# A change to a kernel

A Trainium2 kernel in raw Bass. Each change is traced through the code before it is run; then its result is given, and at the end why.

## The inputs

From the reference program:

~~~python
D_MODEL = 1024
BATCH = 1
SEQ = 1024
DEPTH = 1
DEC_BATCH = 1
DEC_SEQ = 512
PAST_LEN = 128
HEAD_DIM = 64
NA_HEADS = 8
WG_HEADS = 8
WG_KV_HEADS = 2
WG_GROUP = WG_HEADS // WG_KV_HEADS
NA_WIDTH = NA_HEADS * HEAD_DIM
WG_WIDTH = WG_HEADS * HEAD_DIM
WG_KV_WIDTH = WG_KV_HEADS * HEAD_DIM
MIX_WIDTH = NA_WIDTH + WG_WIDTH
IN_WIDTH = 3 * NA_WIDTH + WG_WIDTH + 2 * WG_KV_WIDTH
D_FF = -(-8 * D_MODEL // (3 * 256)) * 256
GRID_W = 64
NA_WIN_ROWS = 8
NA_WIN_COLS = 16
N_META = 16
WINDOW = 128
BLOCK = 128
T5_BUCKETS = 32
T5_MAX_DIST = 128
EPS = 1e-6
NEG_INF = -1e30
SPLITS = (NA_WIDTH, 2 * NA_WIDTH, 3 * NA_WIDTH, 3 * NA_WIDTH + WG_WIDTH,
          3 * NA_WIDTH + WG_WIDTH + WG_KV_WIDTH)
kernel_name = "hybrid_na_swa_encoder"
_drawn_inputs = setup_inputs
def setup_inputs(seed: int = 0) -> dict:
    key = jax.random.key(seed)
    ks = jax.random.split(key, 20)
    f32 = jnp.float32
    def nrm(k, shape, scale):
        return jax.random.normal(k, shape, f32) * scale
    def gain(k, shape):
        return 1.0 + 0.02 * jax.random.normal(k, shape, f32)
    return {
        "x_prompt": nrm(ks[0], (BATCH, SEQ, D_MODEL), 1.0),
        "x_sample": nrm(ks[1], (DEC_BATCH, DEC_SEQ, D_MODEL), 1.0),
        "meta_tokens": nrm(ks[2], (N_META, D_MODEL), 1.0),
        "t5_table": nrm(ks[3], (T5_BUCKETS, WG_HEADS), 0.1),
        "norm1_g": gain(ks[4], (DEPTH, D_MODEL)),
        "w_in": nrm(ks[5], (DEPTH, D_MODEL, IN_WIDTH), D_MODEL ** -0.5),
        "qn_a_g": gain(ks[6], (DEPTH, HEAD_DIM)),
        "kn_a_g": gain(ks[7], (DEPTH, HEAD_DIM)),
        "rpb_a": nrm(ks[8], (DEPTH, NA_HEADS, 2 * NA_WIN_ROWS - 1, 2 * NA_WIN_COLS - 1), 0.1),
        "qn_b_g": gain(ks[9], (DEPTH, HEAD_DIM)),
        "kn_b_g": gain(ks[10], (DEPTH, HEAD_DIM)),
        "sink_b": nrm(ks[11], (DEPTH, WG_HEADS), 0.5),
        "outn_a_g": gain(ks[12], (DEPTH, NA_WIDTH)),
        "outn_b_g": gain(ks[13], (DEPTH, WG_WIDTH)),
        "w_out": nrm(ks[14], (DEPTH, MIX_WIDTH, D_MODEL), MIX_WIDTH ** -0.5),
        "norm2_g": gain(ks[15], (DEPTH, D_MODEL)),
        "w_gate": nrm(ks[16], (DEPTH, D_MODEL, D_FF), D_MODEL ** -0.5),
        "w_up": nrm(ks[17], (DEPTH, D_MODEL, D_FF), D_MODEL ** -0.5),
        "w_down": nrm(ks[18], (DEPTH, D_FF, D_MODEL), D_FF ** -0.5),
    }
def setup_inputs(seed=0):
    import zlib
    import numpy as np
    out = dict(_drawn_inputs(seed))
    spreads = {}
    factors = {'qn_a_g': 4.822,
     'kn_a_g': 5.285,
     'qn_b_g': 4.968,
     'kn_b_g': 4.933,
     'sink_b': 8.0,
     'outn_a_g': 15.765,
     'outn_b_g': 15.586,
     'norm2_g': 5.117,
     't5_table': 3.443,
     'rpb_a': 3.094}
    for name, (base, spread) in spreads.items():
        noise = np.random.default_rng([zlib.crc32(name.encode()), seed]).standard_normal(out[name].shape)
        drawn = base * np.exp(spread * noise) if base else spread * noise
        out[name] = __import__('jax').numpy.asarray(drawn.astype(out[name].dtype))
    for name, factor in factors.items():
        out[name] = (out[name] * factor).astype(out[name].dtype)
    return out
~~~

## The kernel

This version passes the check below. Parts that the changes do not touch are left out, as marked.

~~~python
from contextlib import ExitStack
import numpy as np
import concourse.bass as bass
from concourse import mybir
F32 = mybir.dt.float32
F32R = mybir.dt.float32r
ALU = mybir.AluOpType
ACT = mybir.ActivationFunctionType
P = 128
D = 1024
KT = D // P
SEG = 512
NSEG = 3
NA = 8
HD = 64
META = 16
# ... lines 17 to 21 left out
WIN = 384
MK = META + 2
KEYS = MK + WIN
# ... lines 25 to 33 left out
REL_M = 271
# ... lines 35 to 45 left out
def hybrid_encoder_layer(nc, x_prompt, x_sample, meta_tokens, t5_table, norm1_g, w_in, qn_a_g, kn_a_g,
# ... lines 47 to 57 left out
        return nc.alloc_sbuf_tensor_at(name, list(shape), dtype, offset=BASE + offset)
    class Region:
        def __init__(self, offset):
            self.offset = offset
        def __call__(self, name, shape, dtype=F32):
            t = at(name, shape, dtype, self.offset)
            size = 4
            for s in shape[1:]:
                size *= s
            self.offset += -(-size // 32) * 32
            return t
# ... lines 69 to 115 left out
    s2 = Region(qm_at[2])
    qs = {"prompt": [[s2(f"qs_p{i}{j}", [P, 2 * SEG], F32R) for j in "hl"] for i in range(2)]}
    s2 = Region(v_at + 4 * 640 * 4)
    qs["sample"] = [[s2(f"qs_s{i}{j}", [P, SEG], F32R) for j in "hl"] for i in range(2)]
    bias = [s(f"bias{i}", [P, 3, KEYS]) for i in range(2)]
    bias_rows = s("bias_rows", [P, 3, WIN])
    mask_a = s("mask_a", [P, 3, WIN])
    logit = s("logit", [P, 4, KEYS])
# ... lines 124 to 130 left out
    rinv = s("rinv", [P, 2, 8])
    s = Region(qm_at[2] + KT * SEG * 4)
    woh, wol = s("woh", [P, KT, D], F32R), s("wol", [P, KT, D], F32R)
    woraw = [s(f"woraw{i}", [P, D]) for i in range(2)]
    msh = [s(f"msh{i}", [P, KT, P], F32R) for i in range(2)]
    msl = [s(f"msl{i}", [P, KT, P], F32R) for i in range(2)]
    junk2 = s("junk2", [P, D])
    osq = s("osq", [P, KT, P])
    osum = [s(f"osum{i}", [P, 2, P]) for i in range(2)]
    y_at = END - BASE - 12 * D * 4
    y_at -= y_at % 32
    assert s.offset <= y_at
    y = at("y", [P, 12, D], F32, y_at)
# ... lines 144 to 154 stand in the diff
    line_a_dram = nc.dram_tensor("line_a_dram", [6, NA, LEN_A], F32, kind="Internal").ap()
    line_b_dram = nc.dram_tensor("line_b_dram", [3, NA, LEN_B], F32, kind="Internal").ap()
    table_a = nc.dram_tensor("table_a", [2, 3, NA, P, WIN], F32, kind="Internal").ap()
    table_b = nc.dram_tensor("table_b", [3, NA, P, KEYS], F32, kind="Internal").ap()
    with ExitStack() as ctx:
        bank = [ctx.enter_context(nc.psum_tensor(f"bank{i}", [P, 512], F32)) for i in range(8)]
        def sem(name):
# ... lines 162 to 168 stand in the diff
        line_mm = sem("line_mm")
        line_sum = sem("line_sum")
        line_out = sem("line_out")
# ... lines 172 to 203 left out
        scored = sem("scored")
        maxed = sem("maxed")
        expd = sem("expd")
        p_turned = sem("p_turned")
        p_hi = sem("p_hi")
        p_lo = sem("p_lo")
        pv_done = sem("pv_done")
        m_turned = sem("m_turned")
        m_hi = sem("m_hi")
        m_lo = sem("m_lo")
        vm_ready = sem("vm_ready")
# ... lines 215 to 220 stand in the diff
        bias_full = sem("bias_full")
        wo_scaled = sem("wo_scaled")
        o_sq = sem("o_sq")
# ... lines 224 to 248 left out
        gate_lo = sem("gate_lo")
        up_hi = sem("up_hi")
        up_lo = sem("up_lo")
        down_hi = sem("down_hi")
        down_lo = sem("down_lo")
        gate_mm = sem("gate_mm")
        up_mm = sem("up_mm")
        down_mm = sem("down_mm")
        silu_done = sem("silu_done")
        act_done = sem("act_done")
        act_hi = sem("act_hi")
        act_lo = sem("act_lo")
        y_add = sem("y_add")
        stored = sem("stored")
        def wait(eng, s, v):
            if not isinstance(v, int) or v > 0:
                eng.wait_ge(s, v)
        def waits_apart(eng, *waits):
            for s, v in waits:
                wait(eng, s, v)
            eng.sem_inc(passed[eng.engine], 1)
# ... lines 270 to 272 left out
        def product(pe, out, lhs, rhs, start, stop):
            pe.matmul(out, lhs[0], rhs[0], start=start, stop=False, skip_group_check=True)
            pe.matmul(out, lhs[0], rhs[1], start=False, stop=False, skip_group_check=True)
            return pe.matmul(out, lhs[1], rhs[0], start=False, stop=stop, skip_group_check=True)
# ... lines 277 to 317 left out
        def v_dests(g, kind, i):
# ... lines 319 to 327 left out
            for b, p0, rows, t0 in parts:
                src = b[0:rows, :].rearrange("p (t f) -> p t f", f=P)
                dst = [v[p0:p0 + rows, t0:t0 + 4, bass.ds(c, P)] for v in (vh, vl)]
# ... lines 331 to 350 left out
        class Att:
# ... lines 352 to 359 left out
            def tile(self, p, hh, t):
                return TILE0[self.a] + (2 * p + hh) * self.nt + t
            def head(self, p, hh):
                return 8 * self.a + 2 * p + hh
            def staged(self, p, hh):
                return 10 * self.a + 2 * p + hh
            def q_parts(self, p, hh):
                rows = slice(64 * hh, 64 * hh + 64)
                out = []
                for j, g in enumerate(SEGS[self.seq]):
                    chunk = p + (0 if self.group == "A" else 4)
                    src = qm[rows, g, bass.ds(chunk, 1), :]
                    if self.group == "B":
                        src = src.rearrange("p o c -> p (o c)")
                        dst = [q[rows, j * SEG:(j + 1) * SEG] for q in self.qs[hh]]
                    else:
                        src = src.rearrange("p o (r t c) -> p (o t) r c", t=self.nt, c=self.cols)
                        dst = [q[rows, :].rearrange("p (t r c) -> p t r c", t=self.nt,
# ... lines 378 to 407 left out
            def o_parts(self, p, hh):
# ... lines 409 to 411 left out
                for half in range(self.nt // 4):
# ... lines 413 to 418 left out
                    for j, g in enumerate(SEGS[self.seq]):
                        dst = qm[rows, g, chunk, :].rearrange("p o (r t c) -> p (o t) r c", r=8, c=self.cols)
                        out.append((o[:, :, 8 * j:8 * j + 8, :], dst[:, 4 * half:4 * half + 4]))
                return out
            def v_of(self, p, hh):
                col = (p * 2 + hh) * HD if self.group == "A" else (p // 2) * HD + 512
                return [v[:, 0:self.nt, bass.ds(col, HD)] for v in (vh, vl)]
            def v_stage(self, hh):
                first = 4 * hh if self.seq == "sample" else 0
                return [v[:, first:first + self.nt, :] for v in (vsh, vsl)]
            def bias_load(self, p, hh):
# ... lines 430 to 432 left out
                src = table_a[0 if self.seq == "prompt" else 1]
# ... lines 434 to 436 left out
        def steps(eng, at_, step):
            def body(p, before):
                for hh in range(2):
                    for t in range(at_.nt):
                        step(p, hh, t, True, hh == 1 or before)
# ... lines 442 to 446 left out
        def back(at_, p, hh, t, lag, now, before):
            if t >= lag:
                return (p, hh, t - lag) if now else None
            if not before:
# ... lines 451 to 454 left out
        def mix_tile(i, slot):
            flat = qm[:, :, :, :].rearrange("p g k c -> p g (k c)")
            seg = flat[:, bass.ds(i // 2, 1), :].rearrange("p o (k c) -> p (o k) c", k=KT)
# ... lines 458 to 463 stand in the diff
            with nc.allow_non_contiguous_dma("bias rows of 31 and per-head gains"):
                sp.dma_start(ident[:, :], c_ident).then_inc(const_in, 16)
                sp.dma_start(head_mean[:, :], c_head_mean).then_inc(const_in, 16)
# ... lines 467 to 480 left out
                for q, seq in enumerate(("prompt", "sample")):
                    R, W = GEO[seq]
                    nt = NT[seq]
                    for k in range(3):
                        t = (0, 1, nt - 1)[k]
                        shift = (base_of_tile(t, nt) - t) * W
                        if seq == "sample":
# ... lines 488 to 492 left out
                        dst = line_a[row:row + 8, off:off + 15 * 3 * W]
                        dst = dst.rearrange("p (a b) -> p a b", b=3 * W)[:, :, 0:n]
                        sp.dma_start(dst, rpb_a[0, :, :, c0 + 15:c0 + 15 + n]).then_inc(line_in, 16)
# ... lines 496 to 499 left out
                for k in range(3):
                    m0 = P if k == 0 else 0
                    b0 = REL_M + (256, 128, 0)[k]
                    sp.dma_start(line_b_dram[k, :, 0:LEN_BM], line_b[:, m0:m0 + LEN_BM]).then_inc(line_out, 16)
                    sp.dma_start(line_b_dram[k, :, LEN_BM:LEN_BM + 511], line_b[:, b0:b0 + 511]).then_inc(line_out, 16)
                sp.wait_ge(line_out, 16 * 7)
            phase_end(sp, END_OF["setup"])
            def norm_loads(g):
                sp.dma_start(g1[g][:, :], norm1_g.broadcast_to((P, D))).then_inc(g_in, 16)
                for m, rows, _, src in norm_tiles(g):
                    wait(sp, turned, 2 * (m - 3) + 2)
                    sp.dma_start(xt[g][m % 3][0:rows, :], src).then_inc(x_in[m % 3], 16)
                phase_end(sp, END_OF[f"norm{g}"])
            def lay_out_a(q):
                R, W = GEO["prompt" if q == 0 else "sample"]
                for c in range(W):
                    src = line_a_dram[3 * q, 0:1, PAD_A + (R - 1) * 3 * W - c:][0]
                    src = bass.AP(src.tensor, src.offset, [[LEN_A, 3 * NA], [-3 * W, R], [1, WIN]])
                    dst = table_a[q].rearrange("k h (r c) j -> (k h) r c j", c=W)[:, :, c, :]
                    sp.dma_start(dst, src).then_inc(table_out, 16)
            def lay_out_b():
                for k0, n, off in ((0, MK, P - 1), (MK, WIN, LEN_BM + P - 1)):
                    src = line_b_dram[0, 0:1, off:][0]
                    src = bass.AP(src.tensor, src.offset, [[LEN_B, 3 * NA], [-1, P], [1, n]])
                    dst = table_b[:, :, :, k0:k0 + n].rearrange("k h p c -> (k h) p c")
                    sp.dma_start(dst, src).then_inc(table_out, 16)
# ... lines 526 to 540 left out
            def attention_loads(a):
                A = Att(a)
                if A.group == "A":
                    sp.dma_start(mask_a[:, :, :], c_mask_a[0 if A.seq == "prompt" else 1]).then_inc(att_const, 16)
                sp.wait_ge(table_out, 16 * (8 + 2 if a < 2 else 8 + 2 + 16))
                def load(p, hh):
                    dst, src = A.bias_load(p, hh)
                    sp.dma_start(dst, src).then_inc(bias_in[hh], 16)
# ... lines 549 to 578 left out
            sp.dma_start(y[:, 0:8, :], x_of["prompt"].rearrange("(t p) d -> p t d", p=P)).then_inc(y_in, 16)
            for k in range(KT):
                wait(sp, wo_lo, k - 1)
# ... lines 582 to 584 left out
            sp.dma_start(g2[:, :], norm2_g.broadcast_to((P, D))).then_inc(g2_in, 16)
# ... lines 586 to 588 left out
            def ffn_loads(f, first):
                for dst, src, s_in, s_free in ((graw, gate_cols[:, :, bass.ds(f * P, P)], gate_in, gate_lo),
# ... lines 591 to 593 left out
                    sp.dma_start(dst[:, :, :], src).then_inc(s_in, 16)
# ... lines 595 to 601 left out
            for t in range(12):
                sp.wait_ge(y_add, 24 * (NF - 1) + 2 * t + 2)
# ... lines 604 to 607 left out
        def _(pool):
# ... lines 609 to 622 left out
            def attention(a):
# ... lines 624 to 627 left out
                def stage(p, hh):
                    waits_apart(pool, (q_hi, A.staged(p, hh) + 1))
# ... lines 630 to 633 left out
                def masks(p, hh):
# ... lines 635 to 637 left out
                    for k in range(3):
                        b_, r_, m_ = (x.rearrange(order, k=3, c=A.cols) for x, order in (
                            (bias[hh][:, k, MK:KEYS], "p (k r c) -> p k r c"),
                            (bias_rows[:, k, :], "p (r k c) -> p k r c"),
                            (mask_a[:, k, :], "p (k r c) -> p k r c")))
                        op = pool.tensor_tensor(b_, r_, m_, ALU.add)
                    op.then_inc(bias_ready, 1)
                for hh in range(2):
                    stage(0, hh)
                for hh in range(2):
                    masks(0, hh)
# ... lines 649 to 666 stand in the diff
                            masks(p, 1)
                        if hh == 1:
                            masks(p + 1, 0)
                    if now and t == nt - 1:
                        h = A.head(p, hh)
                        waits_apart(pool, (o_done, h))
                        col = (p * 2 + hh) * HD if A.group == "A" else (p // 2) * HD + 512
                        for src, dst in ((vmh, bdh), (vml, bdl)):
                            v = f32(src[:, bass.ds(col, HD)]).rearrange("p (o d) -> p o d", o=1)
                            own = block[:, 0:nt].rearrange("p (t o) -> p t o", o=1)
                            op = pool.tensor_tensor(
                                dst[:, 0:nt * HD].rearrange("p (t d) -> p t d", d=HD),
                                v.broadcast_to((P, nt, HD)), own.broadcast_to((P, nt, HD)), ALU.mult)
                        op.then_inc(vm_ready, 1)
                        if hh == 1:
                            pool.wait_ge(vm_ready, h + 1)
# ... lines 683 to 699 left out
            with pool.Fori(0, 6) as i:
                for slot in range(2):
                    waits_apart(pool, (ms_hi, i * 2 + slot + 1))
# ... lines 703 to 714 left out
        def _(act):
            phase_end(act, END_OF["setup"])
            def norm(g):
# ... lines 718 to 724 left out
                for k, (m, rows, c0, _) in enumerate(tiles):
# ... lines 726 to 729 left out
                    act.activation(rms[0:rows, m:m + 1], ssq[0:rows, m:m + 1], ACT.Sqrt, bias=eps[0:rows, :],
                                   scale=1.0 / D).then_inc(rms_done, 1)
# ... lines 732 to 735 left out
            def weight_hi(g, it, slot, free):
# ... lines 737 to 739 left out
                act.activation(wh[slot][:, :, :], wraw[slot][:, :, :], ACT.Copy).then_inc(w_hi, 1)
            def project(g):
# ... lines 742 to 744 left out
                def body(it, kind, i):
                    normed_slots = (0, 1) if kind == "q" else (0,)
                    j0 = normed_number(g, kind, 0, i)
                    for slot in range(2):
# ... lines 749 to 756 left out
                        else:
                            act.wait_ge(v_turned, v_number(g, kind, i))
                            src, dst = us[0][2][:, 0:SEG], raw[1][:, 0:SEG]
                            if kind == "kv":
                                W = 16 if g == 2 else 8
                                src = src.rearrange("p (r t c) -> p t r c", r=8, c=W)
                                dst = dst.rearrange("p (t r c) -> p t r c", r=8, c=W)
                            op = act.activation(dst, src, ACT.Copy)
                            if g == 0:
                                src = us[1][2][:, 0:META].rearrange("p (o c) -> p o c", o=1)
                                op = act.activation(vtm[:, :].rearrange("p (o c) -> p o c", o=8),
                                                    src.broadcast_to((P, 8, META)), ACT.Copy)
# ... lines 769 to 778 left out
                    if kind != "q":
                        act.wait_ge(v_turned, v_number(g, kind, i) + 1)
                        for src, hi, _ in v_dests(g, kind, i):
                            op = act.activation(hi, src, ACT.Copy)
                        if g == 0:
                            c = 4 * P if kind == "kvb" else i * P
                            op = act.activation(vmh[:, bass.ds(c, P)], bank[5][:, 0:P], ACT.Copy)
                        op.then_inc(v_hi, 1)
                        act.wait_ge(normed, j0 + 1)
                        for x, hi, _, _ in k_parts(g, kind, i):
                            op = act.activation(hi, x, ACT.Copy)
                        op.then_inc(k_hi, 1)
                pairs(act, body)
                phase_end(act, END_OF[f"proj{g}"])
            def attention(a):
                A = Att(a)
# ... lines 795 to 802 stand in the diff
                for hh in range(2):
                    stage(0, hh, True)
                def step(p, hh, t, now, before):
                    if now:
                        n = A.tile(p, hh, t)
                        act.wait_ge(maxed, n + 1)
                        x = logit[:, t % 4, :]
                        act.activation(x, x, ACT.Exp, bias=negm[:, hh, t:t + 1], scale=-1.0,
                                       accum_out=lsum[:, hh, t:t + 1]).then_inc(expd, 1)
                    b = back(A, p, hh, t, 2, now, before)
                    if b:
                        m = A.tile(*b)
                        act.wait_ge(p_turned, m + 1)
                        if t == 2 and before:
                            act.wait_ge(m_turned, A.head(*head_before(p, hh)) + 1)
                        last_block = base_of_tile(b[2], nt) + 2
                        ago = 1 if A.seq == "prompt" else 2
                        wait(act, pv_done, m - b[2] + last_block - ago * nt + 1)
                        act.activation(A.pt_out(b[1], b[2])[0],
                                       bank[2 + b[2] % 2][:, 0:WIN].rearrange("p (k c) -> p k c", c=P), ACT.Copy
                                       ).then_inc(p_hi, 1)
                    if t == 2 and before:
                        h = A.head(*head_before(p, hh))
                        act.wait_ge(m_turned, h + 1)
                        rows = META * nt
# ... lines 828 to 837 stand in the diff
                        stage(p + 1, 1)
                steps(act, A, step)
                phase_end(act, END_OF[f"att{a}"])
# ... lines 841 to 849 left out
            for k in range(KT):
                act.wait_ge(wo_in[k % 2], 16 * (k // 2 + 1))
                act.activation(woraw[k % 2][:, :], woraw[k % 2][:, :], ACT.Copy,
                               scale=out_gain[:, k:k + 1]).then_inc(wo_scaled, 1)
                act.wait_ge(wo_scaled, k + 1)
                act.activation(woh[:, k, :], woraw[k % 2][:, :], ACT.Copy).then_inc(wo_hi, 1)
            def mix_hi(i, slot, first=False):
                if not first:
                    act.wait_ge(mix_mm, (i - 1) * 4 + slot * 2 + 2)
                act.activation(msh[slot][:, :, :], mix_tile(i, slot), ACT.Copy).then_inc(ms_hi, 1)
# ... lines 860 to 886 left out
            act.activation(rms[:, 0:12], ssq[:, 0:12], ACT.Sqrt, bias=eps[:, :], scale=1.0 / D).then_inc(y_root, 1)
# ... lines 888 to 896 left out
            def split_hi(rw, hi, s_in, s_mm, used, f, s_hi):
                act.wait_ge(s_in, (f + 1) * 16)
                if used is not None:
                    act.wait_ge(s_mm, used)
                act.activation(hi[:, :, :], rw[:, :, :], ACT.Copy).then_inc(s_hi, 1)
            split_hi(graw, gh, gate_in, gate_mm, None, 0, gate_hi)
            def ffn(f, first, last):
                split_hi(uraw, uh, up_in, up_mm, None if first else f * 3, f, up_hi)
                for u in range(3):
                    act.wait_ge(gate_mm, f * 3 + u + 1)
                    if not first:
                        act.wait_ge(act_lo, (f - 1) * 3 + u + 1)
                    act.activation(act_f[:, u * SEG:(u + 1) * SEG], bank[u][:, :], ACT.Silu
                                   ).then_inc(silu_done, 1)
# ... lines 911 to 913 left out
                for u in range(3):
                    act.wait_ge(act_done, f * 3 + u + 1)
# ... lines 916 to 924 left out
        def _(dve):
# ... lines 926 to 938 left out
            def norm(g):
# ... lines 940 to 947 left out
                for k, (m, rows, c0, _) in enumerate(tiles):
# ... lines 949 to 952 left out
                    dve.scalar_tensor_tensor(out=x, in0=x, scalar=rms[0:rows, m:m + 1], in1=g1[g][0:rows, :],
                                             op0=ALU.mult, op1=ALU.mult).then_inc(xn_done, 1)
# ... lines 955 to 994 left out
            def attention(a):
                A = Att(a)
                nt = A.nt
                if A.group == "A":
# ... lines 999 to 1002 left out
                    for hh in range(2):
                        dve.memset(bias[hh][:, :, 0:META], 0.0)
                        op = dve.memset(bias[hh][:, :, META:MK], MASKED)
                    op.then_inc(b_zero, 1)
                    dve.wait_ge(b_zero, a // 2 + 1)
                def biases(p, hh):
                    if A.group == "B":
                        dve.wait_ge(bias_in[hh], bias_count(a, p, hh))
                        col = sink[:, bass.ds(p * 2 + hh, 1)].rearrange("p (k o) -> p k o", k=1)
                        dve.tensor_copy(bias[hh][:, :, META:META + 1], col.broadcast_to((P, 3, 1)))
                        dve.memset(bias[hh][:, :, META + 1:MK], MASKED).then_inc(bias_full, 1)
# ... lines 1014 to 1023 stand in the diff
                    q = A.qs[hh][0]
                    dve.tensor_copy(q[other, :], q[own, :]).then_inc(q_dup, 1)
                for hh in range(2):
                    double_q(0, hh)
                def step(p, hh, t, now, before):
                    b = back(A, p, hh, t, 1, now, before)
# ... lines 1030 to 1046 stand in the diff
                        dve.tensor_tensor(pml[0:rows, :], bank[2][0:rows, WIN:WIN + P], f32(pmh[0:rows, :]),
                                          ALU.subtract).then_inc(m_lo, 1)
                    b = back(A, p, hh, t, 3, now, before)
                    if b:
                        dve.wait_ge(p_hi, A.tile(*b) + 1)
# ... lines 1052 to 1065 stand in the diff
                norm(g)
                project(g)
            for a in (0, 1):
                attention(a)
# ... lines 1070 to 1073 left out
            for k in range(0, KT, 2):
                wait(dve, wo_lo, k)
# ... lines 1076 to 1079 left out
            with dve.Fori(0, 6) as i:
                for slot in range(2):
                    dve.wait_ge(o_sq, i * 2 + slot + 1)
                    dve.tensor_reduce(osum[slot][:, :, :], osq[:, :, :].rearrange("p (g k) c -> p g c k", g=2),
                                      mybir.AxisListType.X, ALU.add).then_inc(o_sum, 1)
# ... lines 1085 to 1087 left out
                    for half in range(2):
                        dve.wait_ge(mix_mm, i * 4 + slot * 2 + half + 1)
                        yt = y[:, bass.ds(i * 2 + slot, 1), half * 512:half * 512 + 512]
                        yt = yt.rearrange("p o c -> p (o c)")
                        for group in range(2):
                            if group:
                                dve.wait_ge(mix_part, i * 4 + slot * 2 + half + 1)
# ... lines 1095 to 1102 left out
            def evac2(i, slot):
                for b in range(2):
                    dve.wait_ge(turned2_hi, i * 4 + slot * 2 + b + 1)
                    src = bank[2 * slot + b][:, :].rearrange("p (k c) -> p k c", c=P)
# ... lines 1107 to 1109 left out
            def normed2(i, slot, first):
# ... lines 1111 to 1113 left out
                dve.scalar_tensor_tensor(out=xn[slot][:, :],
                                         in0=y[:, bass.ds(tile_, 1), :].rearrange("p o c -> p (o c)"),
                                         scalar=rms[:, bass.ds(tile_, 1)], in1=g2[:, :],
                                         op0=ALU.mult, op1=ALU.mult).then_inc(xn2_done, 1)
# ... lines 1118 to 1124 left out
                evac2(5, slot)
            phase_end(dve, END_OF["mnorm"])
            def add_down(f):
                for t in range(12):
# ... lines 1129 to 1135 stand in the diff
                for u in range(3):
# ... lines 1137 to 1143 stand in the diff
                    dve.tensor_tensor(actl[:, c], act_f[:, c], f32(acth[:, c]), ALU.subtract).then_inc(act_lo, 1)
            ffn(0, True)
            with dve.Fori(1, NF) as f:
                ffn(f, False)
            add_down(NF - 1)
        @blk.tensor
        def _(pe):
            pe.wait_ge(const_in, 16 * 14)
            pe.wait_ge(line_in, 16 * 9)
            for k, c0 in enumerate(range(0, LEN_T5, 512)):
                n = min(512, LEN_T5 - c0)
                pe.matmul(bank[k][0:NA, 0:n], t5_sb[:, :], bucket[:, c0:c0 + n], start=True, stop=True
                          ).then_inc(line_mm, 1)
            phase_end(pe, END_OF["setup"])
            def norm(g):
                for m, rows, _, _ in norm_tiles(g):
                    pe.wait_ge(xn_done, m + 1)
                    for b in range(2):
                        wait(pe, turned_lo, 2 * (m - 2) + b + 1)
                        for k in range(4):
                            c = (4 * b + k) * P
                            op = pe.transpose(bank[2 * (m % 2) + b][:, k * rows:(k + 1) * rows],
# ... lines 1166 to 1168 left out
            def project(g):
                sq, rt = sq_of[g // 2], rt_of[g // 2]
                def body(it, kind, i):
# ... lines 1172 to 1180 left out
                    for slot in range(2):
# ... lines 1182 to 1192 left out
                        else:
                            v = v_number(g, kind, i)
                            waits_apart(pe, (v_copied, v + 1), (v_lo, v))
# ... lines 1196 to 1203 left out
            def attention(a):
# ... lines 1205 to 1207 left out
                def step(p, hh, t, now, before):
                    if now:
# ... lines 1210 to 1213 left out
                        wait(pe, maxed, n - 1)
                        S = bank[t % 2]
                        win, met = A.k_window(p, hh, t)
                        for j in range(2):
                            q = A.qs[hh][j][:, t * P:(t + 1) * P]
                            pe.matmul(S[:, MK:KEYS], q, win, start=(j == 0), stop=False, skip_group_check=True)
                            op = pe.matmul(S[:, 0:MK], q, met, start=False, stop=(j == 1), skip_group_check=True)
                        op.then_inc(scored, 1)
                    b = back(A, p, hh, t, 2, now, before)
                    if b:
                        m = A.tile(*b)
                        pe.wait_ge(scaled, m + 1)
                        wait(pe, p_lo, m - 1)
                        for c in range(3):
                            op = pe.transpose(bank[2 + b[2] % 2][:, c * P:(c + 1) * P],
                                              logit[:, b[2] % 4, MK + c * P:MK + (c + 1) * P], ident[:, :])
                        op.then_inc(p_turned, 1)
                    rows = META * nt
                    if t == 2 and before:
                        hp = head_before(p, hh)
# ... lines 1234 to 1240 stand in the diff
                    if b:
                        blocks = [x for x in range(nt) if A.tiles_of_block(x)[-1] == b[2]]
                        v = A.v_stage(b[1])
                        for x in blocks:
                            pe.wait_ge(p_lo, A.tile(*b) + 1)
                            if x == 0:
                                pe.wait_ge(v_staged, A.head(b[0], b[1]) + 1)
                                wait(pe, o_out, A.head(b[0], b[1]) - 1)
                            for half, pt, o in A.pv_parts(b[1], x):
                                op = product(pe, o, (v[0][:, x, :], v[1][:, x, :]), pt,
                                             (x, half) in ((0, 0), (3, 1)), False)
                            op.then_inc(pv_done, 1)
# ... lines 1253 to 1260 stand in the diff
                            op = product(pe, o, bd, (pmh[0:rows, :], pml[0:rows, :]), False, x % 4 == 3)
                        op.then_inc(o_done, 1)
                steps(pe, A, step)
# ... lines 1264 to 1274 left out
            def mix(i, first):
                for slot in range(2):
                    pe.wait_ge(ms_lo, i * 2 + slot + 1)
                    for half in range(2):
                        c = slice(half * 512, half * 512 + 512)
                        if not (first and slot == 0):
                            pe.wait_ge(mix_add, i * 4 + slot * 2 + half - 1)
                        for k in range(KT):
                            op = product(pe, bank[2 * half + k // 4][:, :],
# ... lines 1284 to 1286 left out
                        if half == 0:
# ... lines 1288 to 1290 left out
                            for group in range(2):
                                op = pe.matmul(bank[6][:, group:group + 1], osum[slot][:, group, :],
# ... lines 1293 to 1299 left out
            def turn2(i, first):
                for slot in range(2):
                    pe.wait_ge(xn2_done, i * 2 + slot + 1)
                    for b in range(2):
                        if not first:
                            pe.wait_ge(turned2_lo, (i - 1) * 4 + slot * 2 + b + 1)
                        for k in range(4):
                            c = (4 * b + k) * P
                            op = pe.transpose(bank[2 * slot + b][:, k * P:(k + 1) * P], xn[slot][:, c:c + P],
# ... lines 1309 to 1313 left out
            phase_end(pe, END_OF["mnorm"])
            def gate_or_up(f, first, w, b0, s_lo, s_mm, s_read):
                pe.wait_ge(s_lo, f + 1)
# ... lines 1317 to 1325 stand in the diff
                pe.wait_ge(down_lo, f + 1)
# ... lines 1327 to 1342 stand in the diff
                ffn(f, False, False)
            down(NF - 1, False)
def shape_constants():
    ident = np.eye(P, dtype=np.float32)
    head = np.arange(P) // HD
    head_mean = (head[:, None] == head[None, :]).astype(np.float32) / np.float32(HD)
    block = (np.arange(P)[:, None] // META == np.arange(NA)[None, :]).astype(np.float32)
    mask = np.full((2, P, 3, WIN), MASKED, np.float32)
    for q, seq in enumerate(("prompt", "sample")):
        R, W = GEO[seq]
        nt = NT[seq]
# ... lines 1354 to 1394 left out
~~~

## The check

Each version is built for the chip and then run in the instruction-level simulator with its race detector on. The run must end, and the outputs must be finite and agree with the reference within bounds. A version can fail by a data race, a semaphore race, a deadlock, NaN or inf, wrong values, a read of memory that it has not written, or a refusal by the build. The simulator fills memory that was never written with NaN and refuses most reads of bytes that still belong to an earlier tile.

## Change 1, to the kernel above

~~~diff
--- before.py
+++ after.py
@@ -144,11 +144,11 @@
     s = Region(small)
     h2h, h2l = s("h2h", [P, KT, NSEG * SEG], F32R), s("h2l", [P, KT, NSEG * SEG], F32R)
     ffn_at = s.offset
-    xn = [s(f"xn{i}", [P, D]) for i in range(2)]
-    g2 = s("g2", [P, D])
-    s = Region(ffn_at)
     graw, uraw, draw = (s(n, [P, KT, P]) for n in ("graw", "uraw", "draw"))
     gh, gl, uh, ul, dh, dl = (s(n, [P, KT, P], F32R) for n in ("gh", "gl", "uh", "ul", "dh", "dl"))
+    s2 = Region(s.offset)
+    xn = [s2(f"xn{i}", [P, D]) for i in range(2)]
+    g2 = s2("g2", [P, D])
     act_f = s("act_f", [P, NSEG * SEG])
     acth, actl = s("acth", [P, NSEG * SEG], F32R), s("actl", [P, NSEG * SEG], F32R)
     assert s.offset <= y_at
@@ -162,7 +162,8 @@
             return ctx.enter_context(nc.semaphore(name))
         phase_done = sem("phase_done")
         passed = {e.engine: sem(f"passed_{n}") for e, n in
-                  ((nc.vector, "vector"), (nc.gpsimd, "gpsimd"), (nc.tensor, "tensor"))}
+                  ((nc.vector, "vector"), (nc.gpsimd, "gpsimd"), (nc.tensor, "tensor"),
+                   (nc.scalar, "scalar"))}
         const_in = sem("const_in")
         line_in = sem("line_in")
         line_zero = sem("line_zero")
@@ -215,6 +216,7 @@
         o_done = sem("o_done")
         inv_done = sem("inv_done")
         scaled = sem("scaled")
+        meta_kept = sem("meta_kept")
         o_out = sem("o_out")
         v_staged = sem("v_staged")
         q_dup = sem("q_dup")
@@ -458,6 +460,9 @@
             return seg[:, :, bass.ds((i % 2) * 2 * P + slot * P, P)]
         def wrapped(p):
             return p % 4
+        UP_BANKS = [bank[5], bank[3], bank[4]]
+        def down_bank(t, half):
+            return [bank[3], bank[4], bank[6], bank[7]][2 * (t % 2) + half]
         blk = ctx.enter_context(nc.Block())
         @blk.sync
         def _(sp):
@@ -649,18 +654,16 @@
                 def step(p, hh, t, now, before):
                     b = back(A, p, hh, t, 1, now, before)
                     if b:
-                        m, h = A.tile(*b), A.head(b[0], b[1])
+                        m = A.tile(*b)
                         if b[2] == 0:
-                            waits_apart(pool, (inv_done, m + 1), (m_turned, h - 1))
+                            waits_apart(pool, (inv_done, m + 1), (m_turned, A.head(b[0], b[1]) - 1))
                         else:
                             waits_apart(pool, (inv_done, m + 1))
-                        by = rinv[:, b[1], b[2]:b[2] + 1]
                         pool.tensor_scalar(pmeta[:, b[1], b[2] * META:(b[2] + 1) * META],
-                                           logit[:, b[2] % 4, 0:META], by, None, ALU.mult)
-                        x = logit[:, b[2] % 4, MK:KEYS]
-                        pool.tensor_scalar(x, x, by, None, ALU.mult).then_inc(scaled, 1)
+                                           logit[:, b[2] % 4, 0:META], rinv[:, b[1], b[2]:b[2] + 1], None,
+                                           ALU.mult).then_inc(meta_kept, 1)
                     if now and t == 2 and hh == 1:
-                        pool.wait_ge(scaled, m + 1)
+                        pool.wait_ge(meta_kept, m + 1)
                         stage(p + 1, 0)
                     if now and t == nt - 2:
                         if hh == 0 and before:
@@ -795,8 +798,7 @@
                 nt = A.nt
                 def stage(p, hh, first=False):
                     if not first:
-                        act.wait_ge(scored, A.tile(p - 1, hh, nt - 1) + 1)
-                        act.wait_ge(o_out, A.head(p - 1, 0))
+                        waits_apart(act, (scored, A.tile(p - 1, hh, nt - 1) + 1), (o_out, A.head(p - 1, 0)))
                     for src, hi, _ in A.q_parts(wrapped(p), hh):
                         op = act.activation(hi, src, ACT.Copy)
                     op.then_inc(q_hi, 1)
@@ -828,10 +830,16 @@
                         act.activation(pmh[0:rows, :], bank[2][0:rows, WIN:WIN + P], ACT.Copy).then_inc(m_hi, 1)
                     if t == A.last and before:
                         hp = head_before(p, hh)
-                        act.wait_ge(o_done, A.head(*hp) + 1)
+                        waits_apart(act, (o_done, A.head(*hp) + 1))
                         for src, dst in A.o_parts(*hp):
                             op = act.activation(dst, src, ACT.Copy)
                         op.then_inc(o_out, 1)
+                    if now and t == 3:
+                        h = A.tile(p, hh, 0)
+                        waits_apart(act, (pv_done, h if A.seq == "prompt" else h - nt))
+                        for dst, src in zip(A.v_stage(hh), A.v_of(p, hh)):
+                            op = act.activation(dst, src, ACT.Copy)
+                        op.then_inc(v_staged, 1)
                     if now and t == 2 and hh == 1:
                         stage(p + 1, 0)
                     if now and t == nt - 1 and hh == 1:
@@ -1014,10 +1022,6 @@
                         dve.wait_ge(bias_full, 8 * (a // 2) + p * 2 + hh + 1)
                     else:
                         dve.wait_ge(bias_ready, 9 * (a // 2) + p * 2 + hh + 1)
-                def stage_v(p, hh):
-                    for dst, src in zip(A.v_stage(hh), A.v_of(p, hh)):
-                        op = dve.tensor_copy(dst, src)
-                    op.then_inc(v_staged, 1)
                 def double_q(p, hh):
                     dve.wait_ge(q_hi, A.staged(p, hh) + 1)
                     own, other = (slice(64 * e, 64 * e + 64) for e in (hh, 1 - hh))
@@ -1030,17 +1034,21 @@
                     if b:
                         m = A.tile(*b)
                         dve.wait_ge(expd, m + 1)
-                        wait(dve, scaled, m - 2 * nt + 1)
                         dve.reciprocal(rinv[:, b[1], b[2]:b[2] + 1], lsum[:, b[1], b[2]:b[2] + 1]
                                        ).then_inc(inv_done, 1)
                     if now:
                         n = A.tile(p, hh, t)
                         if t == 0:
                             biases(p, hh)
-                        waits_apart(dve, (scored, n + 1), (p_turned, n - 3), (scaled, n - 3))
+                        waits_apart(dve, (scored, n + 1), (p_turned, n - 3), (meta_kept, n - 3))
                         dve.tensor_tensor_reduce(logit[:, t % 4, :], bank[t % 2][:, 0:KEYS],
                                                  bias[hh][:, kind_of_tile(t, nt), :], -1.0, 3e38,
                                                  ALU.add, ALU.min, negm[:, hh, t:t + 1]).then_inc(maxed, 1)
+                    if b:
+                        dve.wait_ge(inv_done, m + 1)
+                        x = logit[:, b[2] % 4, MK:KEYS]
+                        dve.tensor_scalar(x, x, rinv[:, b[1], b[2]:b[2] + 1], None, ALU.mult
+                                          ).then_inc(scaled, 1)
                     if t == 3 and before:
                         rows = META * nt
                         dve.wait_ge(m_hi, A.head(*head_before(p, hh)) + 1)
@@ -1052,14 +1060,10 @@
                         hi, lo = A.pt_out(b[1], b[2])
                         dve.tensor_tensor(lo, bank[2 + b[2] % 2][:, 0:WIN].rearrange("p (k c) -> p k c", c=P),
                                           f32(hi), ALU.subtract).then_inc(p_lo, 1)
-                    if now and t == 3:
-                        h = A.tile(p, hh, 0)
-                        wait(dve, pv_done, h if A.seq == "prompt" else h - nt)
-                        stage_v(p, hh)
                     if now and hh == 1 and t == 3:
                         double_q(p + 1, 0)
-                    if now and hh == 1 and t == nt - 1:
-                        double_q(p + 1, 1)
+                    if hh == 0 and t == 0 and before:
+                        double_q(p, 1)
                 steps(dve, A, step)
                 phase_end(dve, END_OF[f"att{a}"])
             for g in (0, 1):
@@ -1129,7 +1133,7 @@
                     for half in range(2):
                         dve.wait_ge(down_mm, f * 24 + 2 * t + half + 1)
                         yt = y[:, t, half * 512:half * 512 + 512]
-                        dve.tensor_tensor(yt, bank[6 + half][:, :], yt, ALU.add).then_inc(y_add, 1)
+                        dve.tensor_tensor(yt, down_bank(t, half)[:, :], yt, ALU.add).then_inc(y_add, 1)
             def ffn(f, first):
                 if not first:
                     add_down(f - 1)
@@ -1137,7 +1141,7 @@
                     dve.wait_ge(up_mm, f * 3 + u + 1)
                     dve.wait_ge(silu_done, f * 3 + u + 1)
                     a_ = act_f[:, u * SEG:(u + 1) * SEG]
-                    dve.tensor_tensor(a_, bank[3 + u][:, :], a_, ALU.mult).then_inc(act_done, 1)
+                    dve.tensor_tensor(a_, UP_BANKS[u][:, :], a_, ALU.mult).then_inc(act_done, 1)
                 for u in range(3):
                     dve.wait_ge(act_hi, f * 3 + u + 1)
                     c = slice(u * SEG, (u + 1) * SEG)
@@ -1234,7 +1238,7 @@
                         h = A.head(*hp)
                         if not now:
                             pe.wait_ge(p_lo, A.tile(hp[0], hp[1], nt - 2) + 1)
-                        waits_apart(pe, (scaled, A.tile(hp[0], hp[1], nt - 1) + 1), (m_lo, h))
+                        waits_apart(pe, (meta_kept, A.tile(hp[0], hp[1], nt - 1) + 1), (m_lo, h))
                         pe.transpose(bank[2][0:rows, WIN:WIN + P], pmeta[:, hp[1], 0:rows], ident[:, :]
                                      ).then_inc(m_turned, 1)
                     b = back(A, p, hh, t, 4, now, before)
@@ -1253,8 +1257,7 @@
                     if t == A.add_meta and before:
                         hp = head_before(p, hh)
                         h = A.head(*hp)
-                        pe.wait_ge(m_lo, h + 1)
-                        pe.wait_ge(vm_ready, h + 1)
+                        waits_apart(pe, (m_lo, h + 1), (vm_ready, h + 1))
                         for x in range(nt):
                             bd = [y_[0:rows, x * HD:(x + 1) * HD] for y_ in (bdh, bdl)]
                             o = bank[4 + 2 * hp[1] + x // 4][0:HD, (x % 4) * P:(x % 4 + 1) * P]
@@ -1317,9 +1320,11 @@
                 for u in range(3):
                     if not first:
                         pe.wait_ge(s_read, (f - 1) * 3 + u + 1)
+                    if s_mm is up_mm and u and not first:
+                        pe.wait_ge(y_add, f * 24 - 6 + u + 2)
                     c = slice(u * SEG, (u + 1) * SEG)
                     for k in range(KT):
-                        op = product(pe, bank[b0 + u][:, :], (w[0][:, k, :], w[1][:, k, :]),
+                        op = product(pe, b0[u][:, :], (w[0][:, k, :], w[1][:, k, :]),
                                      (h2h[:, k, c], h2l[:, k, c]), k == 0, k == KT - 1)
                     op.then_inc(s_mm, 1)
             def down(f, first):
@@ -1327,16 +1332,18 @@
                 pe.wait_ge(act_lo, f * 3 + 3)
                 for t in range(12):
                     for half in range(2):
-                        if t or not first:
-                            pe.wait_ge(y_add, f * 24 + 2 * t + half - 1)
+                        if t >= 2 or not first:
+                            pe.wait_ge(y_add, f * 24 + 2 * t + half - 3)
+                        if t == 0:
+                            pe.wait_ge(act_done, f * 3 + half + 2)
                         w = [x[:, 4 * half:4 * half + 4, :].rearrange("p k c -> p (k c)") for x in (dh, dl)]
-                        product(pe, bank[6 + half][:, :], (acth[:, t * P:(t + 1) * P], actl[:, t * P:(t + 1) * P]),
+                        product(pe, down_bank(t, half)[:, :], (acth[:, t * P:(t + 1) * P], actl[:, t * P:(t + 1) * P]),
                                 w, True, True).then_inc(down_mm, 1)
             def ffn(f, first, second):
-                gate_or_up(f, first, (gh, gl), 0, gate_lo, gate_mm, silu_done)
+                gate_or_up(f, first, (gh, gl), bank[0:3], gate_lo, gate_mm, silu_done)
                 if not first:
                     down(f - 1, second)
-                gate_or_up(f, first, (uh, ul), 3, up_lo, up_mm, act_done)
+                gate_or_up(f, first, (uh, ul), UP_BANKS, up_lo, up_mm, act_done)
             ffn(0, True, False)
             ffn(1, False, True)
             with pe.Fori(2, NF) as f:
~~~

### Trace

1. Hunks in order.
 - `xn`, `g2` move from `ffn_at` to the offset after `dl`, over `act_f`, `acth`.
 - `passed` gains `nc.scalar`; semaphore `meta_kept` is new.
 - `UP_BANKS` = banks 5, 3, 4; `down_bank` picks 3, 4 (even t) or 6, 7 (odd t).
 - Pool keeps only the meta multiply into `pmeta` and increments `meta_kept`; its self-wait moves to that name.
 - ACT: two waits become `waits_apart`; it takes over the `v_stage` copies and `v_staged`.
 - DVE: `stage_v` goes; the `scaled` wait before `reciprocal` goes; the logit wait becomes `meta_kept`; DVE scales the logit window and increments `scaled`; `double_q(p + 1, 1)` becomes `double_q(p, 1)` one step later.
 - PE: the meta transpose waits on `meta_kept`; two waits merge; up and down use new banks with new `y_add` and `act_done` waits.

2. Overlay. `graw` to `dl` take 9 × 4 KiB = 36864 bytes, so `g2` sits at `ffn_at` + 45056 to 49152, below the region's end at + 55296. Does `act_f` overwrite a live `xn`? `ACT.Silu` waits on `gate_mm`, which PE produces after `phase_end(pe, END_OF["mnorm"])`, behind the last transposes of `xn`. `g2` is read by `normed2`, which feeds those transposes. That ordering holds. The wait in front of the `g2` load and the base `small` are in omitted lines; the printed lines show no new tenant there. The raw and split weight buffers keep their offsets.

3. Logit slots. Tile n writes `logit[:, t % 4, :]` after `(p_turned, n - 3)` and `(meta_kept, n - 3)`. With n = 4 both want 1: tile 0 has been transposed and Pool has read its meta columns. PE's `p_turned` follows `pe.wait_ge(scaled, m + 1)`, so DVE's in-place multiply is finished too. For n below 4 the values are not positive and the waits vanish properly. Pool reads columns 0:META while DVE rewrites MK:KEYS: the bytes are disjoint.

4. The new DVE multiply. It reads `rinv`, written by the same engine moments before. The Trainium skill's VectorE page says the automatic per-op DRAIN does not make a same-engine read-after-write safe, and that a semaphore does. `dve.wait_ge(inv_done, m + 1)` provides it. `m` and `b` are still those of lag 1, since `b` is reassigned only afterwards. ACT's `Exp` is behind `expd` m + 1, so x is final. A [P, 1] pointer scalar with an SBUF tensor is an ordinary operand.

5. Is `rinv` overwritten while Pool still reads it, with the wait of `m - 2 * nt + 1` gone? With nt = 4, tile m = 8 reuses tile 0's column. DVE has passed the step for tile 8, whose wait was `meta_kept` ≥ 5, so tile 0's read is over. In the drain, m is the last n and the same wait, already passed, covers it. Closed by the `n - 3` wait.

6. `pmeta`. Pool writes after `m_turned` h - 1 at tile 0 of a head, as before. PE transposes after `meta_kept` for tile nt - 1, and Pool's increment sits on the multiply itself. Each tile increments `meta_kept` once and `scaled` once, from one engine each. Pool's self-wait at t = 2 uses `m` of tile 1, defined because b is set there. `h` dropped from that block is assigned again before its use at nt - 1.

7. V staging on ACT. At t = 3 of prompt head 1, nt = 8, the wait is `pv_done` ≥ TILE0 + 8: head 0's eight blocks are consumed before the shared slots 0:8 change. Sample uses slots 4·hh and waits for two heads ago, which matches. Can ACT sit there for ever? PE reaches the previous head's last tile at its step 3 (lag 4), needing `p_lo` from DVE step 2, which needs `p_hi` from ACT step 1. PE's transpose on that step wants `scaled` of tile 1, from DVE step 2, which needs `expd` of tile 1. All precede ACT's wait, so no cycle forms. If `A.last` is 3, ACT first waits `o_done`; that needs `m_lo` of DVE step 3, which needs `m_hi` of ACT step 2 and expd of tile 2. It progresses too. PE's first new use, x == 0, waits `v_staged` head + 1. The sources are F32R values already split, so the copy repeats no meaningful rounding.

8. `waits_apart(act, …)` needs `passed[act.engine]`, which the added entry supplies. Nothing printed waits on it; nonpositive integer waits are skipped.

9. `double_q`. The staged order was (0,0), (0,1), (1,0), (1,1). Now (1,0) still goes at hh = 1, t = 3, and (1,1) at p = 1, hh = 0, t = 0, so `q_dup` counts stay in order, also with nt = 4. PE first needs (1,1) a whole head later. Its `q_hi` comes from ACT's `stage(p + 1, 1)` at (0, 1, nt - 1), behind `scored` of that last tile, so PE no longer reads the old halves. At the tail, `double_q(4, 1)` would run in the drain step with p = 4, t = 0; the drain's lines are left out, but lag 1 of the last tile has to be taken in a step of t = 0, and ACT stages (4,1). The phase total remains ten.

10. FFN banks, down. Index i = 2t + half reuses the bank of i - 4, which needs `y_add` ≥ 24f + i - 3: exactly the code's `2 * t + half - 3`. For t = 1, not first, i = 2 wants 24f - 1, the previous round's i = 22. For t = 11, half 1, i = 23 wants 24f + 20, after i = 19. In the first round t = 0 and 1 need none: banks 6 and 7 are fresh after the phase, and banks 3 and 4 are guarded by `act_done` 3f + 2 and 3f + 3, the reads of u = 1 and u = 2. `down_bank` agrees in DVE's `add_down`.

11. Up after down. At f = 1, u = 1 (bank 3) waits `y_add` 24 - 6 + 3 = 21: i = 20 of down(0) added. u = 2 waits 22: i = 21 added from bank 4. Bank 5 is never a down bank and is covered by `act_done`. DVE runs `add_down(f - 1)` before waiting on `up_mm` of f, so there is no mutual wait. The PSUM page's rule on engines sharing a bank and quadrant is respected: DVE's late adds in 6 and 7 overlap PE in 5, 3 and 4. `b0[u]` indexes a list in both calls.

12. No fault followed from any place. The riskiest access is DVE's in-place window multiply beside Pool's meta read, closed by `inv_done` m + 1 in front and `scaled` and `meta_kept` behind; next is the reuse of banks 3 and 4, closed by the `f * 24 - 6 + u + 2` wait. What remains open lies in omitted lines, chiefly the `g2` load's wait. The forecast is a pass.

Verdict before the run: it passes the check (chance of passing: 85 in 100).

### Result

The version passed the check.

## Why change 1 passed

A near version deadlocked:

~~~text
DeadlockException: Deadlock detected!
simulate(): machine quiescent with 7 timeline(s) still parked — deadlock:
  Core 0: PE waits for DVE, DVE waits for PE.
  The program has branches, so an instruction said to be still to come may never run.
  Core 0: PE is stuck at I-8016 (EventSemaphore, just before kernel.py:1220): q_dup (Sem164) is 11 and must be >= 12. DVE I-5043 (TensorCopy, kernel.py:1026) would add 1, but comes 28 instructions after I-5000, where DVE is stuck; 12 more instructions would add to it.
[cut]
~~~

From that version to this one (the hunks that bear on the fault; 6 others are left out):

~~~diff
--- before.py
+++ after.py
@@ -1060,5 +1063,5 @@
                     if now and hh == 1 and t == 3:
                         double_q(p + 1, 0)
-                    if now and hh == 0 and t == 0 and before:
+                    if hh == 0 and t == 0 and before:
                         double_q(p, 1)
                 steps(dve, A, step)
~~~

The easiest place to break was the count of `q_dup`. Every attention phase owns ten numbers, since `staged` returns `10 * self.a + 2 * p + hh`. DVE has to reach all ten: `double_q(0, 0)` and `double_q(0, 1)` at the start, `double_q(p + 1, 0)` four times at `hh == 1 and t == 3`, and the deferred `double_q(p, 1)` four times. The last of these, `double_q(4, 1)`, falls in the tail, where `now` is false. This version therefore tests `if hh == 0 and t == 0 and before:` without `now`. ACT supplies its `q_hi` from `stage(p + 1, 1)` at p = 3.

The near version had `if now and hh == 0 and t == 0 and before:`. Its phase 0 gave nine increments. Phase 1's two opening calls made eleven, but the second head has number 11 and PE needs `staged` + 1 = 12. The message says the same: `q_dup` "is 11 and must be >= 12". DVE I-5043, a `double_q` copy, comes 28 instructions after I-5000, where DVE was stuck, likely on scores that PE had yet to produce. The rule, that a semaphore wait holds until its count arrives, comes from the message and the code. The FFN bank hunks do not touch `q_dup`.

On a chip. No chip run of this version is shown, and a pass in the simulator leaves that open.

The trace in hindsight. Step 9 decided it: it placed `double_q(4, 1)` in the tail and found that "The phase total remains ten", which the near version's nine confirms by contrast. That step rested partly on the omitted lines of `steps`, inferring a tail step with t = 0; the near run's single missing increment now supports it. Step 12 named the in-place window multiply as the riskiest access, while the place that did break nearby was step 9's count. The pass settles, for the simulator, the doubt about the `g2` load's wait in steps 2 and 12. The bank arithmetic of steps 10 and 11 recounts: waits of 21 and 22 at f = 1, and 24f + 20 for the last product.

To carry over. When a once-per-head increment is deferred into a later step of a pipelined loop, count the phase total through the tail where `now` is false, and compare it with the stride the waiting engine uses, here `10 * self.a`.
